# A change to a kernel

A Trainium2 kernel in Tile for eight cores. Each change is traced through the code before it is run; then its result is given, and at the end why.

## The inputs

From the reference program:

~~~python
D_MODEL = 1024
BATCH = 1
SEQ = 512
DEPTH = 2
GRID_W = 64
CTX_LEN = 256
D_MIX = D_MODEL
HEAD_DIM = 64
D_ATT = D_MIX // 4
D_RWKV = D_MIX // 4
D_POOL = D_MIX // 4
D_FOUR = D_MIX - D_ATT - D_RWKV - D_POOL
N_Q_HEADS = D_ATT // HEAD_DIM
N_KV_HEADS = 2
D_KV = N_KV_HEADS * HEAD_DIM
N_RWKV_HEADS = D_RWKV // HEAD_DIM
POOL_WINDOWS = (2, 4, 8, 16)
N_POOL_GROUPS = 4
POOL_GROUP = D_POOL // N_POOL_GROUPS
N_FOUR_GROUPS = 4
FOUR_GROUP = D_FOUR // N_FOUR_GROUPS
DECAY_RANK = 32
ICL_RANK = 32
GATE_RANK = 64
D_FF = 2816
Q_BLOCK = 128
ROPE_THETA = 10000.0
LN_EPS = 1e-5
QK_EPS = 1e-6
GN_EPS = 64e-5
N_SUB = 3
DEEPNORM_ALPHA = (2 * DEPTH) ** 0.25
DEEPNORM_BETA = (8 * DEPTH) ** -0.25
SPLIT_SIZES = (D_ATT, D_KV, D_KV, D_RWKV, D_RWKV, D_RWKV, D_RWKV, D_POOL, D_FOUR)
D_IN = D_ATT + 2 * D_KV + 4 * D_RWKV + D_POOL + D_FOUR
kernel_name = "hybrid_headgroup_dit_block"
F32 = jnp.float32
~~~

The reference program's inputs, by name, type and shape, before any split over the cores:

~~~text
x: bfloat16 [1, 512, 1024]
c: bfloat16 [1, 1024]
ctx: bfloat16 [1, 256, 1024]
c_ctx: bfloat16 [1024]
w_mod: bfloat16 [2, 1024, 9216]
b_mod: bfloat16 [2, 9216]
ln_g: bfloat16 [2, 3, 1024]
ln_b: bfloat16 [2, 3, 1024]
w_ffn_in: bfloat16 [2, 2, 1024, 5632]
w_ffn_out: bfloat16 [2, 2, 2816, 1024]
w_in: bfloat16 [2, 1024, 2048]
q_norm_g: bfloat16 [2, 64]
k_norm_g: bfloat16 [2, 64]
rwkv_mu: bfloat16 [2, 6, 256]
decay_w0: bfloat16 [2, 2, 256]
decay_w1: bfloat16 [2, 2, 256, 32]
decay_w2: bfloat16 [2, 2, 32, 256]
icl_a0: bfloat16 [2, 2, 256]
icl_a1: bfloat16 [2, 2, 256, 32]
icl_a2: bfloat16 [2, 2, 32, 256]
gate_g1: bfloat16 [2, 256, 64]
gate_g2: bfloat16 [2, 64, 256]
k_k: bfloat16 [2, 256]
k_a: bfloat16 [2, 256]
r_k: bfloat16 [2, 4, 64]
gn_g: bfloat16 [2, 256]
gn_b: bfloat16 [2, 256]
pool_w: bfloat16 [2, 4, 64, 64]
pool_scale: bfloat16 [2, 256]
fourier_w: bfloat16 [2, 256, 256]
w_out: bfloat16 [2, 1024, 1024]
~~~

## The kernel

This version passes the check below. Parts that the changes do not touch are left out, as marked.

~~~python
import math
import numpy as np
import concourse.bass as bass
from concourse import mybir
F32, F16, BF, I32 = mybir.dt.float32, mybir.dt.float16, mybir.dt.bfloat16, mybir.dt.int32
A, O, AX_X = mybir.ActivationFunctionType, mybir.AluOpType, mybir.AxisListType.X
G8 = [list(range(8))]
ALL, HEAD = ("core_a", "core_b", "hbm"), ("core_a", "core_b")
ALPHA = 4.0 ** 0.25
CDEC = -math.exp(-0.5)
YS = 1.0 / 64
PSB = {"F": 2, "D": 2, "Q": 2, "A": 2}
# ... lines 13 to 30 left out
def _host_tables():
# ... lines 32 to 58 left out
    for d in range(2):
        st, ic = (strict, incl) if d == 0 else (strict.T, incl.T)
        mg.append(np.block([[st, ic], [st, ic]]))
        lv = []
# ... lines 63 to 77 left out
def kernel(tc, ins, outs):
    nc = tc.nc
    V, S, T, GP, SP = nc.vector, nc.scalar, nc.tensor, nc.gpsimd, nc.sync
# ... lines 81 to 88 left out
    with es:
# ... lines 90 to 95 left out
        def ps(shape, dt=F32, tag="Q"):
            n = 1
            for q in shape[1:]:
                n *= q
            full = pp.tile([128, 512 if dt == F32 else 1024], dt, tag="ps" + tag, name="ps" + tag, bufs=PSB[tag])
            v = full[0:shape[0], 0:n]
            if len(shape) == 3:
                v = v.rearrange("p (a b) -> p a b", a=shape[1])
            elif len(shape) == 4:
                v = v.rearrange("p (a b c) -> p a b c", a=shape[1], b=shape[2])
            return v
# ... lines 107 to 132 left out
            def t(self, shape, dt, name, at=None):
                n = 4 if dt == F32 else 2
                for q in shape[1:]:
                    n *= q
                n = (n + 31) // 32 * 32
                if at is None:
                    at = self.off
                    self.off += n
                    assert self.off <= self.base + self.size, (name, self.off - self.base)
                self.pos[name] = at
                uid[0] += 1
                nm = f"{name}_{uid[0]}"
                return ov.tile(shape, dt, name=nm, tag=nm, offset=at)
        RA = Arena(0, 64 * 1024)
        AA = Arena(64 * 1024, 39 * 1024)
        def bc(ap, axis, n):
            sh = list(ap.shape)
            sh.insert(axis, n)
            return ap.unsqueeze(axis).broadcast_to(sh)
        def gather(dst, src, pat="R p f -> S p R f"):
            with tc.collective(replica_groups=G8, shared_outs=[dst], sems=1) as cc:
                (rs,) = cc.sems
                inc = cc.remote_dma_broadcast_einops(dst, src, remote_sem=rs, repeat=pat)
                cc.wait_inc(rs, inc, acquire=[dst])
        def a2a(dst, src):
            with tc.collective(replica_groups=G8, shared_outs=[dst], sems=1) as cc:
                (rs,) = cc.sems
                inc = cc.remote_dma_broadcast_einops(dst, src, remote_sem=rs, rearrange="R p S f -> S p R f")
                cc.wait_inc(rs, inc, acquire=[dst])
        def after(x, y):
            tc.add_manual_dep(x.ins, y.ins.name, mybir.DependencyInfo(mybir.DependencyClass.NoSync, mybir.DependencyReason.DATA), reason="act table")
        eye = ct([128, 128], F16, "eye")
# ... lines 165 to 198 left out
        cs = slice(0, 64)
        S.dma_start(out=crow[0:8, :], in_=ins["c"][0, :].rearrange("(k p) -> k p", p=128))
        S.dma_start(out=crow[8:16, :], in_=ins["c_ctx"][:].rearrange("(k p) -> k p", p=128))
        GP.dma_start(out=eye[:], in_=cd["eye"][:, :])
        SP.dma_start(out=bm0[0:3, :], in_=bm_src(0, 0))
        wm_load(0, 0, [(RA.t([128, 8, 384], BF, "wm00"), 0, 8)], True)
        S.dma_start(out=xin[0:32, :], in_=ins["ctx"][0, :, :])
        SP.dma_start(out=xin[32:64, :], in_=ins["x"][0, bass.ds(pid * 32, 32), :])
        SP.dma_start(out=xin[64:96, :], in_=ins["x"][0, bass.ds(pid * 32 + 256, 32), :])
        GP.dma_start(out=pra[0:48, :], in_=ins["ln_g"][:, :, :].rearrange("l s (k p) -> (l s k) p", p=128))
        GP.dma_start(out=pra[48:96, :], in_=ins["ln_b"][:, :, :].rearrange("l s (k p) -> (l s k) p", p=128))
        GP.dma_start(out=prb[6:8, cs], in_=ins["decay_w0"][:, 0, :])
        GP.dma_start(out=prb[8:10, cs], in_=ins["icl_a0"][:, 0, :])
        GP.dma_start(out=prb[10:12, cs], in_=ins["k_k"][:, :])
        GP.dma_start(out=prb[12:14, cs], in_=ins["k_a"][:, :])
        GP.dma_start(out=prb[14:16, cs], in_=ins["r_k"][:, 0, :])
        GP.dma_start(out=prb[16:18, cs], in_=ins["pool_scale"][:, :])
        GP.dma_start(out=prb[18:22, :], in_=ins["gn_g"][:, :].rearrange("l (k p) -> (l k) p", p=128))
        GP.dma_start(out=prb[22:26, :], in_=ins["gn_b"][:, :].rearrange("l (k p) -> (l k) p", p=128))
# ... lines 218 to 282 left out
        def run(g):
            for _ in g:
                pass
# ... lines 286 to 301 left out
        def send_h(h, st):
            dst = ap_.tile([128, 8, 8, 32], F16, name="hT" + st, tag="hT" + st, bufs=1)
# ... lines 304 to 330 left out
        def post2(r, p, l, j, st, nxt):
# ... lines 332 to 341 left out
            if nxt is not None:
                gg, bb, _ = mods[nxt[0]]
# ... lines 344 to 357 left out
        def ffn_run(jobs, hooks={}, tail=(), fin=None, fill=(), pre={}):
            AA.reset()
            fb = [{"sl": [AA.t([128, 256], F32, "silu") for _ in range(2)], "act": AA.t([128, 3, 256], F16, "act"),
                   "snd": AA.t([128, 8, 8, 32], F16, "snd"), "rcv": AA.t([128, 8, 8, 32], F16, "rcv")} for _ in range(2)]
            def gu(i, m):
                l, j, st, _ = jobs[i]
# ... lines 364 to 370 left out
                sl = bu["sl"][m % 2]
                S.activation(sl[0:mw, :], pg[0:mw, 0, :], A.Silu)
                V.tensor_tensor(bu["act"][0:mw, m, :], sl[0:mw, :], pg[0:mw, 1, :], O.mult)
            def dn(i):
                l, j, st, _ = jobs[i]
                wd, bu, ga = wdn[l, j], fb[i % 2], mods[l][2]
                for k in range(8):
                    if k % 2 == 0:
                        py = ps([128, 2, 8, 32], tag="D")
# ... lines 380 to 388 left out
            def psum_(i):
                l, j, st, _ = jobs[i]
# ... lines 391 to 527 left out
        def mixer(l, last, nxt):
# ... lines 529 to 534 left out
            st8 = lambda t: t.rearrange("p (s t) -> p s t", s=8)
            st4 = lambda t: t.rearrange("p (s t) -> p s t", s=4)
            H0, H1 = slice(0, 64), slice(64, 128)
            hrow = lambda hf: slice(64 * hf, 64 * hf + 64)
            f3 = lambda t: t.rearrange("p c k -> p (c k)")
            class K:
                pass
            KD = {}
            for kind, nc_, tg in (("c", 2, "D"), ("l", 4, "F")):
                o = K()
                o.n, o.N, o.tg, o.kind = nc_, 64 * nc_, tg, kind
                N = o.N
                o.zA = RA.t([128, 3, N], F16, "zA" + kind)
                o.zB = RA.t([128, 3, N + 2], F16, "zB" + kind)
                o.p2p = RA.t([128, 2 * N + 2], F16, "p2p" + kind)
                KD[kind] = o
            kc, kl = KD["c"], KD["l"]
            pj = {}
            def setup():
                V.memset(kc.zB[H0, :, 0:1], 0.0)
                V.memset(kc.zB[H1, :, 129:130], 0.0)
                V.memset(kl.zB[H0, :, 0:1], 0.0)
                V.memset(kl.zB[H1, :, 257:258], 0.0)
                for o in (kc, kl):
                    V.memset(o.p2p[:, 0:1], 0.0)
                    V.memset(o.p2p[:, 2 * o.N + 1:2 * o.N + 2], 0.0)
            def proj(st):
                hh = hT[st]
                o = kc if st == "c" else kl
                wf = d["wf"]
                if st != "b":
                    pj[o.kind] = ps([128, 2 * o.N])
                o2 = 257 if st == "b" else 1
                p = pj[o.kind][:, o2 - 1:o2 + 255]
                for k in range(8):
                    T.matmul(p, wf[:, k, 0:128], hh[:, k, :], start=k == 0, stop=k == 7)
                yield
                p = ps([128, 256], tag="F")
                for k in range(8):
                    T.matmul(p, wf[:, k, 128:256], hh[:, k, :], start=k == 0, stop=k == 7)
                S.copy(o.p2p[:, o2:o2 + 256], p)
                yield
                for co, cw, units in ((320, 128, (0, 1)), (448, 64, (2,))):
                    p = ps([128, 256], tag="F")
                    for k in range(8):
                        T.matmul(p[0:cw, :], W_[:, k, co:co + cw], hh[:, k, :], start=k == 0, stop=k == 7)
                    for i, u in enumerate(units):
                        rows = hrow(i)
                        s0, s1 = sc[rows, u:u + 1], sc[rows, 3 + u:4 + u]
                        if st == "c":
                            S.activation(o.zA[H0, u, :], p[rows, 0:128], A.Copy, scale=s0)
                            S.activation(o.zA[H1, u, :], p[rows, 128:256], A.Copy, scale=s0)
                            V.tensor_scalar(o.zB[H0, u, 1:130], p[rows, 0:129], s1, None, O.mult)
                            V.tensor_scalar(o.zB[H1, u, 0:129], p[rows, 127:256], s1, None, O.mult)
                        else:
                            hr = H0 if st == "a" else H1
                            S.activation(o.zA[hr, u, :], p[rows, :], A.Copy, scale=s0)
                            if st == "a":
                                S.activation(o.zB[hr, u, 1:257], p[rows, :], A.Copy, scale=s1)
                            else:
                                V.tensor_scalar(o.zB[hr, u, 1:257], p[rows, :], s1, None, O.mult)
                    yield
                if st == "b":
                    V.tensor_copy(kl.zB[H1, :, 0:1], kl.zB[H0, :, 256:257])
                    V.tensor_copy(kl.zB[H0, :, 257:258], kl.zB[H1, :, 1:2])
            at = {}
            def projt_alloc():
                AA.reset()
                at["sendA"] = AA.t([128, 8, 96], F16, "sendA")
                at["sendB"] = AA.t([64, 8, 96], F16, "sendB")
# ... lines 605 to 609 left out
                at["at0"] = AA.off
# ... lines 611 to 617 left out
            def projt(st):
                hh = hT[st]
                i0 = {"a": 0, "b": 2, "c": 4}[st]
                qk, vpf = at["qk"], at["vpf"]
                for i in (i0, i0 + 1):
                    p = ps([128, 320], tag="A")
                    for k in range(8):
                        T.matmul(p, hh[:, k, 128 * (i % 2):128 * (i % 2) + 128], W_[:, k, 0:320], start=k == 0, stop=k == 7)
                    V.tensor_copy(qk[:, i, :], p[:, 0:128])
                    S.copy(vpf[:, i, :], p[:, 128:320])
                    yield
            def qkprep(st):
                i0 = {"a": 0, "b": 2, "c": 4}[st]
                r = slice(2 * i0, 2 * i0 + 4)
                qk = at["qk"][:].rearrange("p i (q c) -> p (i q) c", q=2)[:, r]
                t1, t2, ss = at["qt1"][:, r], at["qt2"][:, r], at["ss"]
                GP.tensor_tensor(t2, qk, qk, O.mult)
                yield
                V.tensor_reduce(ss[:, 0, r], t2, AX_X, O.add)
                yield
                GP.tensor_tensor(t1, qk, d["gc"][:].rearrange("p i q c -> p (i q) c")[:, r], O.mult)
                sw = lambda a, e: a.rearrange("p a (i e) -> p a i e", e=2)[:, :, :, e]
                gs12 = d["gs"][:].rearrange("p i q c -> p (i q) c")[:, r]
                for e in range(2):
                    GP.tensor_tensor(sw(t2, e), sw(qk, 1 - e), sw(gs12, e), O.mult)
                GP.tensor_tensor(t1, t1, t2, O.add)
                S.activation(ss[:, 1, r], ss[:, 0, r], A.Ln, scale=1.0 / 64, bias=eps_t[:, 1:2])
                S.activation(ss[:, 1, r], ss[:, 1, r], A.Exp, scale=-0.5)
                yield
                V.tensor_tensor(at["qk16"][:, r], t1, bc(ss[:, 1, r], 2, 64), O.mult)
                yield
# ... lines 649 to 654 stand in the diff
                N, n, tg, kn = o.N, o.n, o.tg, o.kind
                E = lambda nm, dt=F32: RA.t([128, N], dt, nm + kn)
                cn = lambda t: t.rearrange("p (c t) -> p c t", c=n)
                o.cn = cn
                s2 = RA.t([128, 2 * N], F16, "s2" + kn)
                V.tensor_tensor(s2[:], o.p2p[:, 0:2 * N], o.p2p[:, 2:2 * N + 2], O.add)
                hid = RA.t([128, 2 * N], F16, "hid" + kn)
                V.tensor_tensor(hid[:], pj[kn], s2[:], O.add)
                yield
                o.th = th = RA.t([128, 2 * N], F16, "th" + kn)
                th_(S.activation(th[:], hid[:], A.Tanh, scale=sc[:, 12:13]))
                zs = RA.t([128, 3, N], F16, "zs" + kn)
                o.rkv = rkv = RA.t([128, 3, N], F16, "rkv" + kn)
                V.tensor_tensor(zs[:], o.zB[:, :, 0:N], o.zB[:, :, 2:N + 2], O.add)
                V.tensor_tensor(rkv[:], zs[:], o.zA[:], O.add)
# ... lines 670 to 672 left out
                pw_, pa_ = ps([128, N], tag=tg), ps([128, N], tag=tg)
                for hf in range(2):
                    T.matmul(pw_[hrow(hf), :], w2[0:32, :], th[0:32, N * hf:N * hf + N], start=True, stop=True)
                for hf in range(2):
                    T.matmul(pa_[hrow(hf), :], w2[32:64, :], hid[32:64, N * hf:N * hf + N], start=True, stop=True)
                yield
                lw = E("lw")
                th_(S.activation(lw[:], pw_, A.Tanh, bias=sc[:, 6:7], scale=0.5))
                V.tensor_scalar(lw[:], lw[:], 0.5 * CDEC, 0.5 * CDEC, O.mult, O.add)
                ta = E("ta")
                o.lasttanh = th_(S.activation(ta[:], pa_, A.Tanh, bias=sc[:, 7:8], scale=0.5))
                fk = E("fk")
                S.activation(fk[:], ta[:], A.Identity, scale=sc[:, 9:10], bias=sc[:, 10:11])
                ksq = E("ksq", BF)
                S.activation(ksq[:], k_, A.Square, scale=sc[:, 8:9])
                p = ps([128, N], tag=tg)
# ... lines 689 to 694 left out
                Fc = E("Fc")
                V.tensor_tensor_scan(Fc[:], smask[:, 0:n, :].rearrange("p c t -> p (c t)"), lw[:], 0.0, O.mult, O.add)
                o.tth = tth = RA.t([128, n], F32, "tth" + kn)
                V.tensor_scalar(tth[:], cn(Fc[:])[:, :, 63], 0.5, None, O.mult)
                o.q1 = q1 = E("q1")
                V.tensor_tensor(cn(q1[:]), cn(Fc[:]), bc(tth[:], 2, 64), O.subtract)
                yield
                o.X, o.Y = E("X"), E("Yq")
                V.scalar_tensor_tensor(o.X[:], lw[:], scal[:, 4:5], q1[:], O.mult, O.add)
                V.scalar_tensor_tensor(o.Y[:], lw[:], scal[:, 5:6], q1[:], O.mult, O.add)
                o.kd = kd = E("kd", F16)
                V.tensor_tensor(kd[:], k_, fk[:], O.mult)
                o.lw, o.ta, o.fk = lw, ta, fk
                o.aa = aa = E("aa", F16)
                V.tensor_scalar(aa[:], ta[:], 0.5, 0.5, O.mult, O.add)
            def gatebonus(o):
                kn, N = o.kind, o.N
                sendC = at["sendC"]
                if kn == "c" and last:
                    V.memset(sendC[0:64, :, :, 64:96], 0.0)
                    return
# ... lines 716 to 723 stand in the diff
                    S.mul(sendC[0:64, :, 1, 64:96], st8(p[0:64]), 0.5)
# ... lines 725 to 733 stand in the diff
                    else:
                        V.tensor_tensor(sendC[0:64, 4 * hf:4 * hf + 4, 0, 64:96], st4(p[hrow(hf), :]), st4(v_[hrow(hf), :]), O.mult)
                yield
            def gram(o):
                N, n, tg, kn, cn = o.N, o.n, o.tg, o.kind, o.cn
                r_, k_, v_ = o.rkv[:, 0, :], o.rkv[:, 1, :], o.rkv[:, 2, :]
                E = lambda nm, dt=F32: RA.t([128, N], dt, nm + kn)
                rn = o.rn
                ex(S.activation(rn[:], rn[:], A.Ln, scale=float(2 ** 20)))
                ex(S.activation(rn[:], rn[:], A.Exp, scale=-0.5, bias=eps_t[:, 3:4]))
                Em, Ex, Ep = o.lw, o.ta, o.fk
                ex(S.activation(Em[:], o.X[:], A.Exp, scale=scal[:, 6:7]))
                ex(S.activation(Ex[:], o.Y[:], A.Exp, scale=sg))
                ex(S.activation(Ep[:], o.X[:], A.Exp, scale=sg))
# ... lines 748 to 750 left out
                ex(S.activation(et[:], o.tth[:], A.Exp, scale=2.0))
# ... lines 752 to 757 left out
                o.BKf = BKf = RA.t([128, n, 2, 64], F32, "BKf" + kn)
                V.tensor_tensor(BKf[:, :, 0, :], cn(bv[:]), cn(Em[:]), O.mult)
                V.scalar_tensor_tensor(AR[:, :, 0, :], cn(kk[:]), -1.0, cn(Ex[:]), O.mult, O.mult)
                pl, plt = ps([128, n, 64], tag=tg), ps([128, n, 64], tag=tg)
                for hf in range(2):
                    for c in range(n):
                        T.matmul(plt[hrow(hf), c, :], BKf[hrow(hf), c, 0, :], AR[hrow(hf), c, 0, :], start=True, stop=True)
                for hf in range(2):
                    for c in range(n):
                        T.matmul(pl[hrow(hf), c, :], AR[hrow(hf), c, 0, :], BKf[hrow(hf), c, 0, :], start=True, stop=True)
                yield
                V.tensor_tensor(BKf[:, :, 1, :], cn(o.kd[:]), cn(Em[:]), O.mult)
                V.tensor_tensor(AR[:, :, 1, :], cn(r_), cn(Ep[:]), O.mult)
                o.LT = LT = RA.t([128, n, 64], F16, "LT" + kn)
                V.tensor_tensor(LT[:], plt, bc(maskl[:, 7, :], 1, n), O.mult)
                o.LM = [None] + [RA.t([128, n, 64], F16, f"LM{lv}" + kn) for lv in range(1, 6)]
                nq = n // 2
                o.TB = [[RA.t([128, 2, 2, 64], F16, f"TB{q}" + kn) for q in range(nq)] for _ in range(2)]
                V.tensor_tensor(o.LM[1][:], LT[:], bc(maskl[:, 1, :], 1, n), O.mult)
                for q in range(nq):
                    t0 = o.TB[0][q]
                    cs = slice(2 * q, 2 * q + 2)
                    V.tensor_tensor(t0[:, 0], pl[:, cs, :], bc(maskl[:, 6, :], 1, 2), O.mult)
                    V.tensor_tensor(t0[:, 1], LT[:, cs, :], bc(maskl[:, 0, :], 1, 2), O.mult)
                    tv = t0[:].rearrange("p a c k -> p (a c) k")
                    V.tensor_tensor(tv, tv, bc(eye2[:], 1, 4), O.add)
                yield
                PM = V if kn == "c" else GP
                for lv in range(2, 6):
                    (V if lv == 2 else PM).tensor_tensor(o.LM[lv][:], LT[:], bc(maskl[:, lv, :], 1, n), O.mult)
# ... lines 788 to 790 left out
                o.GM = RA.t([128, 2 * n, 128], F16, "GM" + kn)
# ... lines 792 to 794 left out
                o.UVf = o.UV[:].rearrange("p h c k -> p (h c) k")
                o.BKtf = o.BKt[:].rearrange("p h c k -> p (h c) k")
                o.AXf = o.AX[:].rearrange("p h c a k -> p (h c) (a k)")
                o.et = et
            def gram2(o):
                n, tg, kn, cn = o.n, o.tg, o.kind, o.cn
                eh, AR, BKf, AV, BK16, R0, GM, BKt, AX, UV = o.eh, o.AR, o.BKf, o.AV, o.BK16, o.R0, o.GM, o.BKt, o.AX, o.UV
                PM = V if kn == "c" else GP
                S.mul(AV[:, :, 1, :], cn(o.rkv[:, 2, :]), YS)
                PM.tensor_tensor(AV[:, :, 0, :], AR[:, :, 0, :], bc(eh[:], 2, 64), O.mult)
# ... lines 805 to 823 stand in the diff
                yield
# ... lines 825 to 836 stand in the diff
                nq = n // 2
# ... lines 838 to 843 stand in the diff
                        for c in range(2):
# ... lines 845 to 852 stand in the diff
                        for w in ((1,) if lv == 5 else (0, 1)):
                            for c in range(2):
                                for hf in range(2):
                                    rows = hrow(hf)
                                    if w:
# ... lines 858 to 907 stand in the diff
                n, kn = o.n, o.kind
# ... lines 909 to 952 stand in the diff
                if kind == "c" and last:
                    V.memset(sendA[:, :, 64:96], 0.0)
                    V.memset(at["sendC"][64:128, :, 0, 64:96], 0.0)
                    return
                for w in range(2):
# ... lines 958 to 970 stand in the diff
                        S.activation(ov, iv, A.Copy, scale=sc[64:128, 11:12])
                    else:
                        S.copy(ov, iv)
                    yield
            def att_alloc():
                at["qT"] = AA.t([64, 384], F16, "qT")
                at["atb"] = {nm: [AA.t(sh, dt, nm) for _ in range(2)] for nm, sh, dt in (("mx", [128, 2], F32), ("nm", [128, 1], F32), ("ssum", [128, 2], F32), ("pe", [128, 768], F16), ("rs", [128, 1], F32), ("pT", [128, 6, 128], F16))}
            def attend(j):
                sendA, vpf, qT, kT, atb = at["sendA"], at["vpf"], at["qT"], at["kT"], at["atb"]
                qkv = at["qk16"][:].rearrange("p (i q) c -> p i q c", q=2)
                ta_, tb_ = (j, j + 2) if j < 2 else (4, 5)
                p = ps([128, 128], tag="A")
# ... lines 983 to 988 stand in the diff
                mx, nm, ssum, pe, rs, pT = [atb[x][j % 2] for x in ("mx", "nm", "ssum", "pe", "rs", "pT")]
                pss = []
# ... lines 991 to 999 stand in the diff
                    V.tensor_scalar(nm[:], mx[:, 0:1], -1.0, None, O.mult)
                for i, (c0, W) in enumerate(parts):
                    ex(S.activation(pe[:, c0:c0 + W], pss[i], A.Exp, bias=nm[:], accum_out=ssum[:, i:i + 1]))
                yield
                if len(parts) == 2:
                    V.tensor_tensor(rs[:], ssum[:, 0:1], ssum[:, 1:2], O.add)
                    V.reciprocal(rs[:], rs[:])
                else:
                    V.reciprocal(rs[:], ssum[:, 0:1])
                k0 = parts[0][0]
                V.tensor_scalar(pe[:, k0:768], pe[:, k0:768], rs[:], None, O.mult)
                yield
                p = ps([128, 6, 128], F16, tag="A")
# ... lines 1013 to 1023 stand in the diff
                    S.activation(sendA[0:64, 4 * j:4 * j + 4, 32:64], ov, A.Copy, scale=d1[0:64])
                else:
                    S.activation(sendA[0:64, 0:4, 64:96], ov, A.Copy, scale=d0[0:64])
                    S.activation(sendA[0:64, 4:8, 64:96], ov, A.Copy, scale=d1[0:64])
                yield
            def weave(main, fills, lead=0):
                fills = list(fills)
                def step():
                    while fills:
                        try:
                            next(fills[0])
# ... lines 1035 to 1037 left out
                for _ in range(lead):
                    step()
                for _ in main:
                    step()
                return fills
            def seq(*gens):
                for g in gens:
                    yield from g
            def call(f, *a):
                f(*a)
                return
                yield
            fk, tb = {}, {"tanh": None, "pre": None, "ex": []}
            def ex(x):
                return x
            def th_(x):
                if tb["tanh"] is not None:
                    after(x, tb["tanh"])
                return x
            def begin():
                setup()
                run(proj("c"))
            def mid1():
                fk["c"] = feat(kc)
                projt_alloc()
                next(fk["c"])
                run(projt("c"))
            def lanes(main, gens, w=1):
                gens = list(gens)
                for _ in main:
                    for _ in range(w):
                        for g in list(gens):
                            if next(g, 1) == 1:
                                gens.remove(g)
                return gens
            def expset():
                S.preload_act_table_set("natural_log_exp_and_others")
            def mid2():
# ... lines 1076 to 1119 stand in the diff
                a2a(at["rcA"][:], at["sendA"][:])
            def sendb():
                a2a(at["rcB"][:], at["sendB"][:])
            def post():
                sendA, sendB, sendC, rcA, rcB, rcC = [at[x] for x in ("sendA", "sendB", "sendC", "rcA", "rcB", "rcC")]
                AA.off = at["at0"]
                wa, wr, wF, w4 = wout[l]
                fA = AA.t([128, 4, 96], F16, "fA")
# ... lines 1128 to 1136 left out
                V.tensor_tensor(fF[64:128], pa(rcC[64:128, :, 0, :])[:, :, 0, :], pa(rcC[64:128, :, 0, :])[:, :, 1, :], O.add)
                pc = rcC[0:64].rearrange("p (m h e) a t -> p m h e (a t)", m=2, h=2)
                for h in range(2):
                    V.tensor_tensor(bg[hrow(h)].rearrange("p m a t -> p m (a t)"), pc[:, :, h, 0, :], pc[:, :, h, 1, :], O.add)
                V.tensor_tensor(bg[:, :, 0, :], bg[:, :, 0, :], bc(PB[:, 22 + 2 * l:24 + 2 * l], 2, 96), O.add)
                V.tensor_tensor(fA[:], pa(rcA[:])[:, :, 0, :], pa(rcA[:])[:, :, 1, :], O.add)
# ... lines 1143 to 1146 left out
                S.copy(fF2[:], pF)
                po2 = [ps([128, 4, 96], tag="F") for _ in range(2)]
                def outp(ph):
                    for m in range(8):
                        ms = slice(128 * m, 128 * m + 128)
                        ops = ([(wa[:, h, ms], fA[:, h, :]) for h in range(4)], [(wF[:, h, ms], fF2[:, h, :]) for h in range(2)], [(wr[:, h, ms], fB[:, h, :]) for h in range(2)])[ph]
                        for i, (w_, x_) in enumerate(ops):
# ... lines 1154 to 1157 left out
                for h in range(2):
                    V.tensor_tensor(y[hrow(h)], py_[0:64, :, h, 0, :], py_[0:64, :, h, 1, :], O.add)
                f2 = lambda t: t.rearrange("p h t -> p (h t)")
                S.activation(ysq[:], f2(y[:]), A.Square)
                pm = ps([128, 192], tag="D")
                pe2 = ps([128, 192], tag="D")
                T.matmul(pm, onesg[:], f2(y[:]), start=True, stop=True)
                T.matmul(pe2, onesgb[:], ysq[:], start=True, stop=True)
                S.activation(gv[:, 0], pm, A.Square)
                V.tensor_tensor(f2(yn[:]), f2(y[:]), pm, O.subtract)
                V.tensor_tensor(gv[:, 1], pe2, gv[:, 0], O.subtract)
                V.tensor_scalar(gv[:, 1], gv[:, 1], 0.0, None, O.max)
                ex(S.activation(gv[:, 0], gv[:, 1], A.Ln, bias=eps_t[:, 2:3]))
                ex(S.activation(gv[:, 0], gv[:, 0], A.Exp, scale=-0.5))
                V.tensor_tensor(yn[:], yn[:], bc(PB[:, 18 + 2 * l:20 + 2 * l], 2, 96), O.mult)
                V.tensor_tensor(f2(yn[:]), f2(yn[:]), gv[:, 0], O.mult)
                V.tensor_tensor(yn[:], yn[:], bg[:, :, 0, :], O.add)
                V.tensor_tensor(fB[:], yn[:], bg[:, :, 1, :], O.mult)
                outp(2)
                with tc.manual_schedule(engines={mybir.EngineType.DVE, mybir.EngineType.Pool}):
                    sts = ("a", "b") if last else GR
                    pr = {}
                    def p1(st):
                        o = {"a": 0, "b": 32, "c": 64}[st]
                        r, rs = post1([(po2[mh][:, :, o:o + 32], slice(4 * mh, 4 * mh + 4)) for mh in range(2)], l, 1, st, False)
                        pr[st] = (r, stats(rs))
                    p1(sts[0])
                    for i, st in enumerate(sts):
                        if i + 1 < len(sts):
                            p1(sts[i + 1])
                        post2(*pr[st], l, 1, st, nxt)
                    if not last:
# ... lines 1190 to 1197 left out
        SP.dma_start(out=prb[0:3, cs], in_=ins["rwkv_mu"][0, 0:3, bass.ds(hd * 64, 64)])
        SP.dma_start(out=prb[3:6, cs], in_=ins["rwkv_mu"][1, 0:3, bass.ds(hd * 64, 64)])
        scal = ct([128, 8], F32, "scal")
        SP.dma_start(out=scal[:], in_=cd["scal"][bass.ds(pid, 1), :].broadcast_to([128, 8]))
        d0, d1, sg = scal[:, 0:1], scal[:, 1:2], scal[:, 2:3]
# ... lines 1203 to 1210 left out
        with tc.manual_schedule(engines=MAN):
            V.tensor_copy(eyeb[:], eye[:])
# ... lines 1213 to 1221 left out
            run(modulation(0, 0, 1, bmT[:]))
# ... lines 1223 to 1226 left out
            for i, nm in enumerate(GR):
# ... lines 1228 to 1232 left out
            for st in GR:
                gg, bb, _ = mods[0]
                u0 = wt([128, 8, 32], F32, "u", 2)
                h0 = RA.t([128, 8, 32], F16, "h0" + st)
                V.tensor_tensor(u0[:], xs[st][:], bc(gg[:, SI[st], 0, :], 2, 32), O.mult)
# ... lines 1238 to 1241 left out
            with tc.collective(replica_groups=G8, shared_outs=[hd_[st][:] for st in GR], sems=3) as cc:
                incs = [cc.remote_dma_broadcast_einops(hd_[st][:], h0s[i][:], remote_sem=cc.sems[i], repeat="R p k t -> S p k R t") for i, st in enumerate(GR)]
# ... lines 1244 to 1250 left out
            eyea = ct([128, 128], F16, "eyea")
            eyed = ct([128, 128], F16, "eyed")
# ... lines 1253 to 1305 left out
        RA.off = 18 * 1024 + 512
# ... lines 1307 to 1325 left out
~~~

## The check

Each version is built for the chip and then run in the instruction-level simulator with its race detector on. The run must end, and the outputs must be finite and agree with the reference within bounds. A version can fail by a data race, a semaphore race, a deadlock, NaN or inf, wrong values, a read of memory that it has not written, or a refusal by the build. The simulator fills memory that was never written with NaN and refuses most reads of bytes that still belong to an earlier tile. Tile gives a tile its slot at its first write; tiles of one tag take their slots in the order in which the code first writes them, while other ready work may be reordered; a deadlock over slots is found when the kernel is built.

## Change 1, to the kernel above

~~~diff
--- before.py
+++ after.py
@@ -649,6 +649,7 @@
                 p = ps([128, 256], F16, tag="A")
                 for i in range(2):
                     T.transpose(p[0:64, 128 * i:128 * i + 128], at["qk16"][:, 2 * (i0 + i) + 1, :], eye[:])
+                yield
                 S.copy(at["kT"][:, 128 * i0:128 * i0 + 256], p[0:64, :])
                 yield
             def feat(o):
@@ -716,8 +717,9 @@
                 r_, v_ = o.rkv[:, 0, :], o.rkv[:, 2, :]
                 sg_ = RA.t([128, 2 * N], F16, "sg" + kn, RA.pos["s2" + kn])
                 V.tensor_scalar(sg_[64:128, :], o.th[64:128, :], 0.5, 0.5, O.mult, O.add)
-                p = ps([128, 2 * N], tag="A")
+                p = ps([128, 2 * N], tag="Q")
                 T.matmul(p[0:64], d["w2"][64:128, :], sg_[64:128, :], start=True, stop=True)
+                yield
                 if kn == "l":
                     S.mul(sgt(sendC[0:64, :, 1, 0:64]), gst(p[0:64]), 0.5)
                 else:
@@ -725,9 +727,10 @@
                 yield
                 pr = RA.t([128, N], F16, "prod" + kn)
                 V.tensor_tensor(pr[:], r_, o.kd[:], O.mult)
-                p = ps([128, N], tag="A")
+                p = ps([128, N], tag="Q")
                 for hf in range(2):
                     T.matmul(p[hrow(hf), :], d["rkb"][hrow(hf), :], pr[hrow(hf), :], start=True, stop=True)
+                yield
                 for hf in range(2):
                     if kn == "l":
                         V.tensor_tensor(sendC[0:64, :, 0, 32 * hf:32 * hf + 32], st8(p[hrow(hf), :]), st8(v_[hrow(hf), :]), O.mult)
@@ -805,19 +808,26 @@
                 PM.tensor_tensor(BK16[:].rearrange("p c a t -> p c (a t)"), BKf[:].rearrange("p c a t -> p c (a t)"), bc(eh[:], 2, 128), O.mult)
                 PM.tensor_tensor(R0[:], AR[:, :, 1, :], bc(eh[:], 2, 64), O.mult)
                 et0 = RA.t([64, 2, n], F32, "et0" + kn)
+                ets = RA.t([64, 2 * n], F32, "ets" + kn)
                 S.copy(et0[:, 0, :], o.et[0:64, :])
                 S.copy(et0[:, 1, :], o.et[64:128, :])
+                ef = et0[:].rearrange("p h c -> p (h c)")
+                S.mul(ets[:], ef, d0[0:64])
+                for f in range(2 * n):
+                    S.activation(ets[:, f:f + 1], ef[:, 2 * n - 1 - f:2 * n - f], A.Identity, scale=d1[0:64], bias=ets[:, f:f + 1])
                 o.Dg = RA.t([64, 2 * n, 64], F16, "Dg" + kn)
-                PM.tensor_tensor(o.Dg[:], bc(eye[0:64, 0:64], 1, 2 * n), bc(et0[:].rearrange("p h c -> p (h c)"), 2, 64), O.mult)
+                PM.tensor_tensor(o.Dg[:], bc(eye[0:64, 0:64], 1, 2 * n), bc(ets[:], 2, 64), O.mult)
                 for hf in range(2):
                     p = ps([128, n, 128], tag="D")
                     for c in range(n):
                         T.matmul(p[:, c, :], BKf[hrow(hf), c, :, :].rearrange("p a t -> p (a t)"), AR[hrow(hf), c, :, :].rearrange("p a t -> p (a t)"), start=True, stop=True)
+                    yield
                     V.tensor_tensor(GM[:, hf * n:hf * n + n, :], p, bc(maskg[:], 1, n), O.mult)
                     yield
                 p = ps([128, n, 128], F16, tag="D")
                 for c in range(n):
                     T.transpose(p[:, c, :], AV[:, c, :, :].rearrange("p a t -> p (a t)"), eye[:])
+                yield
                 pv = p.rearrange("p c (h k) -> p c h k", h=2)
                 S.copy(UV[64:128].rearrange("p h c k -> p c h k"), pv[64:128])
                 S.copy(AX[:, :, :, 0, :].rearrange("p h c k -> p c h k"), pv[0:64])
@@ -825,12 +835,15 @@
                 p = ps([128, n, 128], F16, tag="D")
                 for c in range(n):
                     T.transpose(p[:, c, :], BK16[:, c, :, :].rearrange("p a t -> p (a t)"), eye[:])
+                yield
                 S.copy(BKt[:].rearrange("p h c k -> p c h k"), p.rearrange("p c (h k) -> p c h k", h=2))
                 yield
                 p = ps([128, 2 * n, 64], tag="D")
                 for f in range(2 * n):
                     T.matmul(p[0:64, f, :], GM[64:128, f, 0:64], o.UVf[64:128, f, :], start=True, stop=True)
+                yield
                 S.copy(AX[:].rearrange("p h c a k -> p (h c) a k")[:, :, 1, :], p[0:64])
+                transprep(o)
                 yield
             def merges(o):
                 n, tg, kn = o.n, o.tg, o.kind
@@ -838,6 +851,7 @@
                 o.TTf = RA.t([64, 2, n, 64], F16, "TTf" + kn)
                 Yb = [RA.t([128, 2, 64], F16, f"Y{q}" + kn) for q in range(nq)]
                 for lv in range(1, 6):
+                    pys = []
                     for q in range(nq):
                         tb = o.TB[(lv - 1) % 2][q]
                         py = ps([128, 2, 64], tag=tg)
@@ -845,8 +859,12 @@
                             for hf in range(2):
                                 rows = hrow(hf)
                                 T.matmul(py[rows, c, :], o.LM[lv][rows, 2 * q + c, :], tb[rows, 0, c, :], start=True, stop=True)
-                        S.copy(Yb[q][:], py)
-                    yield
+                        pys.append(py)
+                    yield
+                    for q in range(nq):
+                        S.copy(Yb[q][:], pys[q])
+                    yield
+                    pts = []
                     for q in range(nq):
                         tb, Y = o.TB[(lv - 1) % 2][q], Yb[q]
                         pt = ps([128, 2, 2, 64], tag=tg)
@@ -858,50 +876,58 @@
                                         T.matmul(pt[rows, 1, c, :], Y[rows, c, :], tb[rows, 1, c, :], start=True, stop=True)
                                     else:
                                         T.matmul(pt[rows, 0, c, :], tb[rows, 1, c, :], Y[rows, c, :], start=True, stop=True)
+                        pts.append(pt)
+                    yield
+                    for q in range(nq):
+                        tb, pt = o.TB[(lv - 1) % 2][q], pts[q]
                         if lv < 5:
                             V.tensor_tensor(o.TB[lv % 2][q][:], pt, tb[:], O.add)
                         else:
                             for hf in range(2):
                                 V.tensor_tensor(o.TTf[:, hf, 2 * q:2 * q + 2, :], pt[hrow(hf), 1], tb[hrow(hf), 1], O.add)
                     yield
+            def transprep(o):
+                n, kn = o.n, o.kind
+                m = 2 * n
+                o.UVa, o.UVb = RA.t([128, m, 64], F16, "UVa" + kn, RA.pos["BKf" + kn]), RA.t([128, m, 64], F16, "UVb" + kn, RA.pos["BKf" + kn] + 128 * m)
+                for t_, dx in ((o.UVa, d0), (o.UVb, d1)):
+                    S.mul(t_[64:128], o.UVf[64:128], dx[64:128])
             def trans(o):
                 n, tg, kn = o.n, o.tg, o.kind
                 TTff = o.TTf[:].rearrange("p h c k -> p (h c) k")
                 m = 2 * n
-                o.W1 = W1 = RA.t([64, m, 64], F16, "W1" + kn, RA.pos["Fc" + kn])
+                UVa, UVb = o.UVa, o.UVb
                 W1a, W1b = RA.t([64, m, 64], F16, "W1a" + kn, RA.pos["AR" + kn]), RA.t([64, m, 64], F16, "W1b" + kn, RA.pos["AR" + kn] + 128 * m)
-                UVa, UVb = RA.t([128, m, 64], F16, "UVa" + kn, RA.pos["BKf" + kn]), RA.t([128, m, 64], F16, "UVb" + kn, RA.pos["BKf" + kn] + 128 * m)
                 for b in range(m // 4):
                     p = ps([128, 4, 2, 64], tag=tg)
                     sl = slice(4 * b, 4 * b + 4)
                     for q in range(4):
                         T.matmul(p[0:64, q], TTff[:, 4 * b + q, :], o.AXf[:, 4 * b + q, :], start=True, stop=True)
-                    S.copy(W1[:, sl, :], p[0:64, :, 0, :])
-                    V.tensor_copy(o.UVf[0:64, sl, :], p[0:64, :, 1, :])
-                    V.tensor_scalar(W1a[:, sl, :], W1[:, sl, :], d0[0:64], None, O.mult)
-                    V.tensor_scalar(W1b[:, sl, :], W1[:, sl, :], d1[0:64], None, O.mult)
-                    V.tensor_scalar(UVa[:, sl, :], o.UVf[:, sl, :], d0, None, O.mult)
-                    V.tensor_scalar(UVb[:, sl, :], o.UVf[:, sl, :], d1, None, O.mult)
+                    S.activation(W1a[:, sl, :], p[0:64, :, 0, :], A.Copy, scale=d0[0:64])
+                    V.tensor_scalar(UVa[0:64, sl, :], p[0:64, :, 1, :], d0[0:64], None, O.mult)
+                    S.activation(W1b[:, sl, :], p[0:64, :, 0, :], A.Copy, scale=d1[0:64])
+                    V.tensor_scalar(UVb[0:64, sl, :], p[0:64, :, 1, :], d1[0:64], None, O.mult)
                     yield
                 o.MT = MT = RA.t([64, m, 64], F32, "MT" + kn, RA.pos["zA" + kn])
                 o.NN = NN = RA.t([64, m, 64], F32, "NN" + kn, RA.pos["q1" + kn])
+                o.W1 = W1 = RA.t([64, m, 64], F16, "W1" + kn, RA.pos["Fc" + kn])
                 for b in range(m // 4):
                     pm, pn = ps([128, 4, 64], tag="D"), ps([128, 4, 64], tag=tg)
                     for q in range(4):
                         fa = 4 * b + q
                         fb = m - 1 - fa
-                        T.matmul(pm[0:64, q, :], eyea[0:64, 0:64], o.Dg[:, fa, :], start=True, stop=False)
-                        T.matmul(pm[0:64, q, :], eyed[0:64, 0:64], o.Dg[:, fb, :], start=False, stop=False)
-                        T.matmul(pm[0:64, q, :], W1a[:, fa, :], o.BKtf[0:64, fa, :], start=False, stop=False)
+                        T.matmul(pm[0:64, q, :], W1a[:, fa, :], o.BKtf[0:64, fa, :], start=True, stop=False)
                         T.matmul(pm[0:64, q, :], W1b[:, fb, :], o.BKtf[0:64, fb, :], start=False, stop=True)
                     for q in range(4):
                         fa = 4 * b + q
                         fb = m - 1 - fa
                         T.matmul(pn[0:64, q, :], o.BKtf[:, fa, :], UVa[:, fa, :], start=True, stop=False)
                         T.matmul(pn[0:64, q, :], o.BKtf[:, fb, :], UVb[:, fb, :], start=False, stop=True)
-                    S.copy(MT[:, 4 * b:4 * b + 4, :], pm[0:64])
-                    V.tensor_copy(NN[:, 4 * b:4 * b + 4, :], pn[0:64])
-                    yield
+                    V.tensor_tensor(MT[:, 4 * b:4 * b + 4, :], pm[0:64], o.Dg[:, 4 * b:4 * b + 4, :], O.add)
+                    S.copy(NN[:, 4 * b:4 * b + 4, :], pn[0:64])
+                    yield
+                GP.tensor_tensor(W1[:], W1a[:], W1b[:], O.add)
+                GP.tensor_tensor(o.UVf[0:64], UVa[0:64], UVb[0:64], O.add)
                 o.Hs = RA.t([64, m, 64], F32, "Hs" + kn, RA.pos["lw" + kn])
                 o.Hs16 = RA.t([64, m, 64], F16, "Hs16" + kn, RA.pos["fk" + kn])
             def readq(o):
@@ -909,44 +935,62 @@
                 m = 2 * n
                 o.Qa, o.Qb = RA.t([64, m, 64], F16, "Qa" + kn, RA.pos["hid" + kn]), RA.t([64, m, 64], F16, "Qb" + kn, RA.pos["Yq" + kn])
                 for hf in range(2):
-                    p = ps([128, n, 64], tag="D")
+                    p = ps([128, n, 64], tag="Q")
                     for c in range(n):
                         f = n * hf + c
                         T.matmul(p[0:64, c, :], o.W1[:, f, :], o.GM[0:64, f, 64:128], start=True, stop=False)
                         T.matmul(p[0:64, c, :], eye[:, hrow(hf)], o.R0[:, c, :], start=False, stop=True)
+                    yield
                     sl = slice(n * hf, n * hf + n)
                     S.activation(o.Qa[:, sl, :], p[0:64], A.Copy, scale=d0[0:64])
                     S.activation(o.Qb[:, sl, :], p[0:64], A.Copy, scale=d1[0:64])
                     yield
-            def chain(o, dst_last):
+                o.pr = []
+                for b in range(m // 4):
+                    p = ps([128, 256], tag=o.tg)
+                    for i in range(4):
+                        f = 4 * b + i
+                        T.matmul(p[0:64, 64 * i:64 * i + 64], o.UVf[:, f, :], o.GM[:, f, 64:128], start=i == 0, stop=False)
+                    o.pr.append(p)
+                    yield
+            def readst(o, s_):
                 m = 2 * o.n
-                for st in range(m if dst_last is not None else m - 1):
-                    dst = o.Hs[:, st + 1, :] if st < m - 1 else dst_last
+                for f, q in ((s_, o.Qa), (m - 1 - s_, o.Qb)):
+                    T.matmul(o.pr[f // 4][0:64, 64 * (f % 4):64 * (f % 4) + 64], o.Hs16[:, s_, :], q[:, f, :], start=False,
+                             stop=s_ == m - 1)
+            def chain(o, rd):
+                m = 2 * o.n
+                tg = "D" if o.kind == "l" else o.tg
+                for st in range(m - 1):
+                    dst = o.Hs[:, st + 1, :]
                     if st == 0 and o.kind == "c":
                         V.memset(o.Hs[:, 0, :], 0.0)
                         V.tensor_copy(dst, o.NN[:, 0, :])
-                        continue
-                    p = ps([128, 64], tag=o.tg)
-                    T.matmul(p[0:64, :], o.MT[:, st, :], o.Hs[:, st, :], start=True, stop=True)
-                    V.tensor_tensor(dst, p[0:64, :], o.NN[:, st, :], O.add)
-                    if st == 2 or st == 6:
-                        S.copy(o.Hs16[:, st - 2:st + 2, :], o.Hs[:, st - 2:st + 2, :])
-                    yield
-            def readout(o):
+                    else:
+                        p = ps([128, 64], tag=tg)
+                        T.matmul(p[0:64, :], o.MT[:, st, :], o.Hs[:, st, :], start=True, stop=True)
+                        yield
+                        V.tensor_tensor(dst, p[0:64, :], o.NN[:, st, :], O.add)
+                    if rd:
+                        S.copy(o.Hs16[:, st, :], o.Hs[:, st, :])
+                    yield
+                    if rd and st and st >= rd:
+                        for x in range(0 if st == rd else st - 1, st):
+                            readst(o, x)
+            def readout(o, s0):
                 n, m, sendB = o.n, 2 * o.n, at["sendB"]
                 if o.kind == "c" and last:
                     V.memset(sendB[:, :, 64:96], 0.0)
                     return
+                if s0 == m - 1 or s0 == 0:
+                    S.copy(o.Hs16[:, s0:m, :], o.Hs[:, s0:m, :])
+                else:
+                    S.copy(o.Hs16[:, m - 1:m, :], o.Hs[:, m - 1:m, :])
+                for x in range(s0, m):
+                    readst(o, x)
                 for b in range(m // 4):
-                    p = ps([128, 256], tag=o.tg)
-                    for i in range(4):
-                        f = 4 * b + i
-                        cs = slice(64 * i, 64 * i + 64)
-                        T.matmul(p[0:64, cs], o.UVf[:, f, :], o.GM[:, f, 64:128], start=True, stop=False)
-                        T.matmul(p[0:64, cs], o.Hs16[:, f, :], o.Qa[:, f, :], start=False, stop=False)
-                        T.matmul(p[0:64, cs], o.Hs16[:, m - 1 - f, :], o.Qb[:, f, :], start=False, stop=True)
                     off = 64 if o.kind == "c" else 32 * b
-                    (S.copy if b == 0 else V.tensor_copy)(sendB[0:64, :, off:off + 32], st8(p[0:64, :]))
+                    (S.copy if b == 0 else V.tensor_copy)(sendB[0:64, :, off:off + 32], st8(o.pr[b][0:64, :]))
             def fourpool(kind):
                 sendA, sendB, vpf = at["sendA"], at["sendB"], at["vpf"]
                 i0, n, W = (0, 4, 512) if kind == "l" else (4, 2, 256)
@@ -958,13 +1002,15 @@
                     tb = ((dftl, dftc), (bandl, bandc))[w][kind == "c"]
                     co = (128, 64)[w]
                     fu = AA.t([64, W], F16, f"fu{w}" + kind)
-                    p = ps([128, W], tag="A")
+                    p = ps([128, W], tag="Q")
                     for i in range(n):
                         T.matmul(p[0:64, :], vpf[:, i0 + i, co:co + 64], tb[:, i, :], start=i == 0, stop=i == n - 1)
+                    yield
                     S.copy(fu[:], p[0:64, :])
                     yield
-                    p = ps([128, W], tag="A")
+                    p = ps([128, W], tag="Q")
                     T.matmul(p[64:128, :], (dfth, d["pw"])[w][:], fu[:], start=True, stop=True)
+                    yield
                     dst = (at["sendC"][:, :, 0, :], sendA)[w]
                     ov, iv = (sgt(dst[64:128, :, 0:64]), gst(p[64:128, :])) if kind == "l" else (dst[64:128, :, 64:96], st8(p[64:128, :]))
                     if w:
@@ -983,6 +1029,7 @@
                 T.matmul(p[0:64, :], qkv[:, ta_, 0, :], eyea[:], start=True, stop=False)
                 T.matmul(p[0:64, :], qkv[:, tb_, 0, :], eyed[:], start=False, stop=True)
                 qs = slice(128 * j, 128 * j + 128)
+                yield
                 S.copy(qT[:, qs], p[0:64, :])
                 yield
                 parts = ((0, 512), (512, 256)) if j < 2 else ((512, 256),)
@@ -991,9 +1038,10 @@
                 for i, (c0, W) in enumerate(parts):
                     p = ps([128, W], tag="A")
                     T.matmul(p, qT[:, qs], kT[:, c0:c0 + W], start=True, stop=True)
+                    pss.append(p)
+                yield
+                for i, p in enumerate(pss):
                     V.reduce_max(mx[:, i:i + 1], p, axis=AX_X)
-                    pss.append(p)
-                yield
                 if len(parts) == 2:
                     V.tensor_scalar(nm[:], mx[:, 0:1], mx[:, 1:2], -1.0, O.max, O.mult)
                 else:
@@ -1013,11 +1061,13 @@
                 i0 = k0 // 128
                 for i in range(i0, 6):
                     T.transpose(p[:, i, :], pe[:, 128 * i:128 * i + 128], eye[:])
+                yield
                 V.tensor_copy(pT[:, i0:6, :], p[:, i0:6, :])
                 yield
                 po_ = ps([128, 128], tag="A")
                 for i in range(i0, 6):
                     T.matmul(po_[0:64, :], vpf[:, i, 0:64], pT[:, i, :], start=i == i0, stop=i == 5)
+                yield
                 ov = st4(po_[0:64, :])
                 if j < 2:
                     S.activation(sendA[0:64, 4 * j:4 * j + 4, 0:32], ov, A.Copy, scale=d0[0:64])
@@ -1076,44 +1126,39 @@
                 run(seq(proj("a"), projt("a")))
                 run(fk["c"])
                 expset()
-                fk["kc"] = seq(gram(kc), gram2(kc), merges(kc), trans(kc), chain(kc, None), *([] if last else [readq(kc)]))
+                fk["kc"] = seq(gram(kc), gram2(kc), merges(kc), trans(kc), chain(kc, 0))
                 fk["att"] = seq(qkprep("c"), qkprep("a"))
-                next(fk["kc"])
                 next(fk["kc"])
             def rest():
                 with tc.manual_schedule(engines=MAN):
                     rest_()
             def rest_():
                 kcf, attf = fk["kc"], fk["att"]
-                lanes(proj("b"), [kcf])
+                pb = proj("b")
+                next(pb)
+                lanes(pb, [kcf])
                 S.preload_act_table_set("silu_and_others")
-                sd = fourpool("l")
-                lanes(feat(kl), [kcf, projt("b")])
+                lanes(feat(kl), [kcf, projt("b")], 2)
                 expset()
                 att_alloc()
                 att = seq(attf, *([] if last else [attend(2)]), qkprep("b"), attend(0), attend(1), call(senda))
-                oth = seq(fourpool("c"), gatebonus(kc), sd, gatebonus(kl), call(sendc))
-                left = lanes(seq(gram(kl), gram2m(), trans(kl)), [kcf, att, oth])
-                for _ in kcf:
-                    pass
-                p = ps([128, 64], tag=kc.tg)
+                oth = seq(fourpool("c"), gatebonus(kc), fourpool("l"), gatebonus(kl), call(sendc))
+                left = lanes(gram(kl), [kcf, att, oth], 2)
+                left = lanes(seq(merges(kl), trans(kl)), [gram2(kl)] + left)
+                run(kcf)
+                p = ps([128, 64], tag="D")
                 T.matmul(p[0:64, :], kc.MT[:, 3, :], kc.Hs[:, 3, :], start=True, stop=True)
                 V.tensor_tensor(kl.Hs[:, 0, :], p[0:64, :], kc.NN[:, 3, :], O.add)
-                left = lanes(chain(kl, None), left + [readq(kl)])
+                rq = readq(kl)
+                left = lanes(chain(kl, 4), [rq] + left)
+                run(rq)
+                readout(kl, 6)
+                sendb()
                 for g in left:
                     run(g)
-                readout(kc)
-                readout(kl)
-                sendb()
                 if not last:
                     run(modulation(1, 0, 3, PA[:, 117:126]))
                 post()
-            def gram2m():
-                g2, mg_ = gram2(kl), merges(kl)
-                for i, _ in enumerate(mg_):
-                    next(g2, None)
-                    yield
-                run(g2)
             def sendc():
                 a2a(at["rcC"][:].rearrange("p s a t -> p s (a t)"), at["sendC"][:].rearrange("p s a t -> p s (a t)"))
             def senda():
~~~

### Trace

1. Hunks in order.
 - qkprep tail: a yield between the A-tag transposes and the copy into kT.
 - gatebonus: two PSUM tiles move from tag A to Q, with yields before their readers.
 - gram2: new ets [64, 2n] F32; Dg is built from ets; yields after the D-tag matmuls; transprep(o) is called.
 - merges: pys and pts lists hold nq tiles of tag tg across a yield.
 - transprep/trans: UVa[0:64], UVb[0:64], W1a, W1b are written straight from PSUM; MT takes Dg by addition; W1 and UVf[0:64] are summed on GpSimd.
 - readq: tag Q, plus o.pr, m/4 banks of tag tg. readst is new. chain(o, rd) copies Hs16 and issues reads. readout(o, s0) finishes o.pr.
 - fourpool: tag Q. attend: yields.
 - mid2/rest_: kc sequence without readq; new lane order; readout(kl, 6) then sendb().

2. Dg. `S.mul(ets[:], ef, d0[0:64])` writes all 2n columns. The loop then adds d1 times column 2n-1-f, reading ef rather than ets. For n=2, f=0 takes column 3 and f=3 takes column 0. Entry f is d0·et[f] + d1·et[m-1-f], the sum that the removed eyea and eyed matmuls made. MT adds it from SBUF to one PSUM operand, which is legal on VectorE. This hunk closes.

3. Overlays. UVa and UVb take 128m bytes each at BKf: for n=4, m=8, that is 1024 + 1024 inside BKf's 4·2·64·4 = 2048. Does anything read BKf after transprep? Its readers in gram2 (GM matmuls, BK16) come before it. W1 takes 1024 bytes at Fc, whose size is 256·4 = 1024. UVf rows 0:64 used to be written in trans; now the GP add writes them after both UVa and UVb halves exist, before `o.UVf[:, f, :]` in readq. GpSimd touches only SBUF there. No fault here.

4. Slots of tag F in merges(kl): nq=2, so py0 and py1 take both slots, the copies release them, then pt0 and pt1 take both. gram2(kl), running beside it, uses D. kc uses D with nq=1, one live tile across a yield, and gram2(kl) holds one more D: two of two. Could kc's trans, which writes pm and pn both in D, meet a held gram2(kl) tile? gram2(kl) has about 10 yields. The kc sequence has roughly 10 (gram2), 20 (merges), then trans. About 20 steps are spent before merges(kl) begins, so kc is near step 7 to 10 of its merges and leaves them after gram2(kl) ends. Hidden yields in feat and gram make the count approximate. No deadlock is shown.

5. Tag Q: pj["l"] is held until feat(kl); oth starts after it. Later readq holds one Q tile across a yield and oth one: two of two. Tag A is now used by att alone once projt("b") is finished; its scores hold two tiles and no third A tile is written until both Exp reads are issued. Closed.

6. o.pr for kl. readq yields 4 + 2 = 6 times. chain(kl, 4) yields twice per step, so the first readst is issued after the tenth yield, at st=4: x = 0..3. st=5 gives x=4, st=6 gives x=5. readout(kl, 6) copies Hs16 column 7 and issues x = 6 and 7. Column 6 was copied at st=6. Each x is issued once. `start=i == 0` clears the bank's written bits once, and the Trainium skill's PSUM page says that the following matmuls without the flag overwrite where the bit is clear and add where it is set. So columns 64 to 255 begin fresh, and the group is sound. chain(kl) uses D while o.pr holds both F slots, and merges and trans of kl are over. Closed.

7. The kc half of the read. Before, the kc sequence ended with `chain(kc, None), *([] if last else [readq(kc)])`, and rest_ called `readout(kc)` before `readout(kl)`. Who calls them now? mid2 has `seq(gram(kc), gram2(kc), merges(kc), trans(kc), chain(kc, 0))`: no readq. rest_ has `rq = readq(kl)`, `run(rq)`, `readout(kl, 6)`, `sendb()`. The hunk covers this whole region in unbroken lines, and neither readq(kc) nor readout(kc, ...) occurs. Does chain(kc, 0) do it? With rd = 0, `if rd:` and `if rd and st ...` are both false, so no Hs16 and no readst.

8. Which bytes does that leave? sendB is [64, 8, 96] F16. readout(kl, 6) writes `off = 32 * b` for b = 0 and 1: columns 0:32 and 32:64. Columns 64:96 were written only by readout(kc), from PSUM with off = 64, or by `V.memset(sendB[:, :, 64:96], 0.0)` in the last layer. Is there another printed writer? fourpool binds sendB but stores through sendC and sendA; attend writes sendA; gatebonus writes sendC. None of them fills columns 64:96 of sendB. Some lines of projt_alloc are left out, but nothing printed initialises sendB there, and the old memset for the last layer argues against an initialisation.

9. The reader: `a2a(at["rcB"][:], at["sendB"][:])` sends all 96 columns. In layer 0, it therefore reads 64 partitions × 8 × 32 elements that this tile never wrote. The bytes lie in arena AA at offsets inside sendB's 1536 bytes; they are either fresh NaN fill or left from an earlier overlay tile. In layer 1 they follow ffn_run's tiles in the same arena. Even a hidden zero fill would leave layer 0's context tokens without the recurrent read, hence wrong values.

10. Remaining: attend's reduce now runs over pss in a second loop with the same indices i, and the trans scale operands d0[0:64] match the partitions of their inputs. Nothing further.

11. Weighing: the slot orders hold as far as counted. The unwritten columns 64:96 of sendB are met on every schedule at the first sendb() of layer 0, before any output. The forecast is a refused or NaN-filled read at that all-to-all; wrong values come only if an unseen line fills the tile.

Verdict before the run: it reads memory that it has not written, or goes out of bounds (chance of passing: 4 in 100).

### Result

The version read memory that it had not written, or went out of bounds.

~~~text
concourse.bass_interp.WorkerFailure: Worker process crashed during simulation: 1 (exit code 1), 2 (exit code 1), 3 (exit code 1), 5 (exit code 1), 6 (exit code 1), 8 (exit code 1)
Worker 1 raised RuntimeError: Attempt to read data for sbuf tensor sendB_44_1029 (id: 127) accessed memory that's potentially conflicting with
- silu_32_354 (line 145, id: 84)
~~~

## Trying a fix

Steps 7 to 9 found this fault. The message names sendB_44_1029 (id 127) as the tile read; silu_32_354 (line 145, id 84) is the earlier ffn_run tile in arena AA that still owns bytes there. The repair must supply the context read for columns 64:96.

~~~diff
--- before.py
+++ after.py
@@ -1127,5 +1127,5 @@
                 run(fk["c"])
                 expset()
-                fk["kc"] = seq(gram(kc), gram2(kc), merges(kc), trans(kc), chain(kc, 0))
+                fk["kc"] = seq(gram(kc), gram2(kc), merges(kc), trans(kc), chain(kc, 0), *([] if last else [readq(kc)]), call(readout, kc, 0))
                 fk["att"] = seq(qkprep("c"), qkprep("a"))
                 next(fk["kc"])
~~~

readout(kc, 0) copies all four Hs16 columns, issues x = 0 to 3 and writes columns 64:96; in the last layer it only clears them. The kc accumulator holds one D slot across one yield, beside one D tile of gram2(kl) or trans(kl), and readq(kc) holds one Q beside oth's one: two of two each. The residual risk is hidden yields that shift kc's two-D step in trans, or a second fault behind the first. Chance of passing: 82 in 100.

The patched version stopped with an error in the simulator.

~~~text
concourse.bass_interp.WorkerFailure: Worker process crashed during simulation: 1 (exit code 1), 2 (exit code 1), 3 (exit code 1), 4 (exit code 1), 5 (exit code 1), 6 (exit code 1), 7 (exit code 1), 8 (exit code 1)
Worker 1 raised RuntimeError: I-2058: start=False matmul into psD_2024 outside an open accumulation group in that PSUM bank (none started, already stopped, or the data belongs to another group): missing start=True?
(The other workers' errors are in this exception's `raised`, and on stderr.)
~~~

### A second try, on top of the first

The first fault is gone: readout(kc, 0) now runs and meets a second fault that the absence of any kc read hid. Instruction I-2058 writes psD_2024 with start=False outside an open group. That is likely kc's o.pr, the accumulator of tag D, since kl's uses F. In readst, s_ = m - 1 sets stop on both matmuls. For kl, m = 8, so f = 7 and f = 0 fall in pr[1] and pr[0], and each bank is stopped once. For kc, m = 4, so f = 3 and f = 0 both fall in pr[0]: the Qa matmul closes the bank's group and the Qb matmul comes after it. The set-off is `stop=s_ == m - 1`. Only the last matmul into each bank may carry stop; readst is the one place that issues it for both kinds.

~~~diff
--- before.py
+++ after.py
@@ -958,5 +958,5 @@
                 for f, q in ((s_, o.Qa), (m - 1 - s_, o.Qb)):
                     T.matmul(o.pr[f // 4][0:64, 64 * (f % 4):64 * (f % 4) + 64], o.Hs16[:, s_, :], q[:, f, :], start=False,
-                             stop=s_ == m - 1)
+                             stop=s_ == m - 1 and (m > 4 or f == 0))
             def chain(o, rd):
                 m = 2 * o.n
~~~

With m = 4 only the f = 0 matmul, the last of the eight reads into pr[0], carries stop; with m = 8 both still do, once per bank. Each bank keeps its single start in readq. No slot, byte or order changes. The build had already passed with the kc read in place, so slots are settled; what remains is a wrong value or a race later in the run. Chance of passing: 88 in 100.

The patched version passed the check.

The pass confirms that both faults are gone: the kc read is restored and each accumulation group is closed once, in the simulator, as no chip run was made. The patch cures the fault and gives up no printed part of the change. The `stop` hunk was not run alone. "Only the last matmul into each bank may carry stop" is too wide: `gram` puts `start=True, stop=True` on each column range. The rule binds the group that `o.pr` keeps open.

## Why change 1 failed

The rule that decides the case is the stated check's: the simulator refuses most reads of bytes that still belong to an earlier tile. Before the change, `readout(kc)` wrote columns 64:96 in both layers, in the last by its memset. In arena AA, `sendB` takes bytes 1536 to 3072 and the first two `silu` tiles of `ffn_run` end at 2048, so the unwritten columns of row 0, bytes 1664 to 1728, lie in a silu tile, likely the second. A chip would be harmed too, as the code shows: stale bytes would travel as the context tokens' recurrent read (not run).

The second rule comes from the simulator's message: in the simulator, a matmul of this kernel with start=False needs a group still open in its bank. The old `readout` gave each column range its own start and stop. On a chip this slip alone would do nothing: the Trainium skill's PSUM page says that the flag of a group's last matmul has no observable effect.

The trace in hindsight. The forecast was right, by the right cause. Steps 7 to 9 decided it.

Two counts in step 4 are not borne out by the printed lines: "About 20 steps are spent before merges(kl) begins" and "near step 7 to 10 of its merges". The printed yields give only 1 + 3 + 6 + 4 = 14, though left-out lines of feat and gram may hold more. The step's list also omits gram's 2 printed yields, which come before gram2's 10. On the printed yields alone, kc stands at about the second of its 20 merges steps. That still leaves gram2(kl) finished before kc's trans; the step admitted that its count was approximate.

The refusal settles the doubt in steps 8 and 9 about a hidden initialisation: there was none. Step 6 checked the group for kl only, where it is sound; with m = 4 the same `stop` closed kc's bank one matmul early, in code that the failing version never reached for kc. The patched version adds the tiles of `readq(kc)` in tags Q and D, so its slot order is not identical, but its pass supports the conclusions of steps 4 to 6 in the simulator.

To carry over. When a change splits or reorders generators for two stream kinds, list every column range of each shared send tile and find its writer before the all-to-all that sends the whole tile, in both the ordinary and the last layer. Then recount each shared helper's start and stop flags for both sizes.
